# A change to a kernel

A Trainium2 kernel in raw Bass. Each change is traced through the code before it is run; then its result is given, and at the end why.

## The inputs

From the reference program:

~~~python
D_MODEL = 1024
BATCH = 1
SEQ = 256
DEPTH = 2
N_MIXERS = 2
N_LRU_LAYERS = (DEPTH + 1) // 2
N_POOL_LAYERS = DEPTH // 2
D_FF = 11 * D_MODEL // 4
D_RNN = 5 * D_MODEL // 4
LRU_HEADS = 16
LRU_HEAD_DIM = D_RNN // LRU_HEADS
CONV_WIDTH = 4
LRU_C = 8.0
POOL_WINDOWS = (2, 4, 8, 16)
POOL_GROUPS = len(POOL_WINDOWS)
POOL_GROUP_DIM = D_MODEL // POOL_GROUPS
PLE_DIM = 256
RMS_EPS = 1e-6
DA_HEADS = 4
DA_QK_DIM = 64
DA_V_DIM = 2 * DA_QK_DIM
DA_QK_WIDTH = DA_HEADS * 2 * DA_QK_DIM
DA_WIDTH = DA_HEADS * DA_V_DIM
ROPE_THETA = 500000.0
ROT_DIM = DA_QK_DIM // 4
Q_BLOCK = 128
HG_HEADS = 4
HG_K_DIM = 128
HG_V_DIM = 128
HG_K_WIDTH = HG_HEADS * HG_K_DIM
HG_V_WIDTH = HG_HEADS * HG_V_DIM
HG_CHUNK = 64
FFN_HIDDEN = -(-8 * D_MODEL // (3 * 256)) * 256
NORM_EPS = 1e-6
IN_SIZES = (DA_QK_WIDTH, DA_QK_WIDTH, DA_WIDTH,
            HG_K_WIDTH, HG_K_WIDTH, HG_K_WIDTH, HG_V_WIDTH, HG_V_WIDTH,
            D_MODEL, D_MODEL)
IN_WIDTH = sum(IN_SIZES)
def setup_inputs(seed=0):
    out = dict(first_inputs(seed))
    for name, value in second_inputs(seed + 1).items():
        if name != "x":
            out[name + "_2"] = value
    return out
def setup_inputs(seed=0):
    import zlib
    import numpy as np
    out = dict(_drawn_inputs(seed))
    spreads = {}
    factors = {'lru_b_a': 24.319,
     'lru_b_x': 8.0,
     'da_norm_2': 4.692,
     'hg_norm_2': 7.232,
     'ffn_norm_2': 2.906,
     'final_norm_2': 8.271}
    for name, (base, spread) in spreads.items():
        noise = np.random.default_rng([zlib.crc32(name.encode()), seed]).standard_normal(out[name].shape)
        drawn = base * np.exp(spread * noise) if base else spread * noise
        out[name] = __import__('jax').numpy.asarray(drawn.astype(out[name].dtype))
    for name, factor in factors.items():
        out[name] = (out[name] * factor).astype(out[name].dtype)
    return out
~~~

## The kernel

This version passes the check below. Parts that the changes do not touch are left out, as marked.

~~~python
from contextlib import ExitStack
import numpy as np
import concourse.bass as bass
from concourse import mybir
F32 = mybir.dt.float32
F32R = mybir.dt.float32r
I32 = mybir.dt.int32
U8 = mybir.dt.uint8
ALU = mybir.AluOpType
ACT = mybir.ActivationFunctionType
AX_X = mybir.AxisListType.X
P = 128
S = 256
T = S // P
D = 1024
KT = D // P
F = 2816
R = 1280
RT = R // P
HD = 80
# ... lines 21 to 23 left out
FC = 256
CH = F // FC
RAW = 3
RING = 3
AHEAD = 2
HEADS = 4
# ... lines 30 to 49 left out
POOL_M, POOL_B, POOL_S = 4096, 6144, 7168
Z, Q_B, V_B, A_QK, A_V, G_B, GATE_A, GATE_B = 2048, 4096, 5120, 6144, 8192, 9216, 10240, 12288
# ... lines 52 to 58 left out
SCRATCH = 22784
assert BAND + 2 * 2 * GT * 384 <= SCRATCH
def head_pieces():
    out = []
    for head in range(8):
        row = 0
        while row < HD:
            at = head * HD + row
# ... lines 67 to 70 left out
def build(nc, a, out):
    ctx = ExitStack()
    def sb(name, shape, dt=F32):
        return ctx.enter_context(nc.sbuf_tensor(name, shape, dt))
    def sem(name):
        return ctx.enter_context(nc.semaphore(name))
    with ctx:
# ... lines 78 to 81 left out
        xT = sb("xT", [P, RT, 2, S], F32R)
        xTh, xTl = xT[:, :, 0, :], xT[:, :, 1, :]
# ... lines 84 to 87 left out
        ident = sb("ident", [P, P])
        level_mask = sb("level_mask", [P, len(LEVELS), P], U8)
        scr = sb("scr", [P, SCRATCH])
        stat = sb("stat", [P, 132])
        rrow = sb("rrow", [P, S])
        conv_w = sb("conv_w", [P, 4, RT])
        lru_c = sb("lru_c", [P, 4, RT])
# ... lines 95 to 97 left out
        pos_i = sb("pos_i", [P, T], I32)
        rope = sb("rope", [P, 8, T, ROT])
        one_row = sb("one_row", [P, P])
        lbt = sb("lbt", [P, 12, 2, HEADS])
        psA = ctx.enter_context(nc.psum_tensor("psA", [P, 4, 512], F32))
        psD = ctx.enter_context(nc.psum_tensor("psD", [P, 4, 512], F32))
# ... lines 104 to 118 left out
        hi_ready, lo_ready, block_used = sem("hi_ready"), sem("lo_ready"), sem("block_used")
# ... lines 120 to 124 left out
        param_loaded, param_turned = sem("param_loaded"), sem("param_turned")
# ... lines 126 to 132 left out
        first_hi, first_lo = sem("first_hi"), sem("first_lo")
        turned, xTh_ready, xT_ready = sem("turned"), sem("xTh_ready"), sem("xT_ready")
# ... lines 135 to 170 left out
        for i in range(2):
            plan += [("norm", a["ffn1_norm"][i]), ("ffn", a["ffn1_w_gate"][i], a["ffn1_w_up"][i], a["ffn1_w_down"][i], 0.5)]
            plan += [("norm", a["mix_norm"][i]), ("lru",)] if i == 0 else [("pool", a["mix_norm"][i])]
            plan += [("norm", a["ffn2_norm"][i]), ("ffn", a["ffn2_w_gate"][i], a["ffn2_w_up"][i], a["ffn2_w_down"][i], 0.5)]
            plan += [("ple", a["ple_norm"][i], i)]
        for l in range(2):
            plan += [("renorm", a["attn_norm_2"][0], a["final_norm"])] if l == 0 else [("norm", a["attn_norm_2"][1])]
            plan += [("mix", l)]
            plan += [("norm", a["ffn_norm_2"][l]), ("ffn", a["w_gate_2"][l], a["w_up_2"][l], a["w_down_2"][l], 1.0)]
# ... lines 180 to 186 stand in the diff
        RENORM = [s[0] for s in plan if s[0] in ("norm", "renorm", "pool", "ple")].index("renorm")
        gains.append(a["final_norm"])
        row_gains = [s[-1] for s in plan if s[0] in ("renorm", "rescale")]
        BY_ROWS = [(0, 0), (0, 1), (1, 0), (1, 1)]
        BY_COLUMNS = [(0, 0), (1, 0), (0, 1), (1, 1)]
# ... lines 192 to 198 stand in the diff
        PROJ += [(16 + j, 16) for j in range(4)] + [(20 + j, 20) for j in range(4)]
        NP, NL = len(PROJ), len(LEVELS)
        UNITS = 2 * T
# ... lines 202 to 209 left out
        def _(sp):
# ... lines 211 to 217 left out
            def load(n_at, n, src):
                if isinstance(n_at, int):
                    if n_at == 0:
                        return
                    if n_at >= RAW + 2:
                        sp.wait_ge(lo_ready, n_at - RAW + 1)
                else:
                    sp.wait_ge(lo_ready, n_at - (RAW - 1))
                sp.dma_start(dst(n, src), src).then_inc(early_landed[n - RAW] if n in (RAW, RAW + 1) else raw_landed[n % RAW], 16)
            for stage, nxt in zip(plan, plan[1:] + [("end",)]):
                kind = stage[0]
                if kind == "ffn":
# ... lines 230 to 233 left out
                    with sp.Fori(0, (CH - 3) // 2) as j:
                        for e in range(2):
                            up = wg[:, bass.ds((2 * j + (e + 2)) * FC, FC)], wu[:, bass.ds((2 * j + (e + 2)) * FC, FC)]
                            down = wd[bass.ds((2 * j + (e + 1)) * FC, FC), :]
                            for b, src in enumerate([x.rearrange("(k p) f -> p k f", p=P) for x in (*up, down)]):
# ... lines 239 to 253 left out
                if kind == "ple":
# ... lines 255 to 267 left out
            sp.dma_start(out[0, P:2 * P, 512:D], h[:, 1, 512:D]).then_inc(stored, 16)
            sp.wait_ge(stored, 16 * 3)
        @block.gpsimd
# ... lines 271 to 285 stand in the diff
            for m, w in enumerate((a["lru_w_a"][0], a["lru_w_x"][0])):
                for head, row, tile, part, cnt in head_pieces():
                    col = head * HD - (tile - 1) * P
                    for g in range(2):
                        pool.dma_start(band[part:part + cnt, m, g, tile, col:col + HD],
                                       w[8 * g + head, row:row + cnt, :]).then_inc(band_loaded, 16)
            if row_gains:
                pool.dma_start(gain[:], row_gains[0].rearrange("(o d) -> o d", o=1).broadcast_to([P, D])).then_inc(gain_loaded, 16)
            rescaled = updates = 0
            for stage, nxt in zip(plan, plan[1:] + [("end",)]):
                kind = stage[0]
                if kind == "renorm":
                    pool.wait_ge(gain_loaded, 16 * (rescaled + 1))
                    for i, (t, c) in enumerate(BY_COLUMNS):
                        pool.wait_ge(h_ready, 2 * T * updates + i + 1)
# ... lines 301 to 306 left out
                if kind == "pool":
                    pool.wait_ge(pool_loaded, 48)
                    pool.tensor_tensor(view(POOL_B, D), view(POOL_B, D), view(POOL_S, D), ALU.mult).then_inc(rows_biased, 1)
                if kind in ("ffn", "lru", "pool", "ple", "mix", "renorm", "rescale"):
                    updates += 1
                if kind == "lru":
                    pool.wait_ge(h_ready, 2 * T * (updates + 1))
                    pool.dma_start(view(POOL_M, T, 4, S), a["c_pool"]).then_inc(pool_loaded, 16)
                    pool.dma_start(view(POOL_B, D), a["pool_b"].broadcast_to([P, D])).then_inc(pool_loaded, 16)
                    pool.dma_start(view(POOL_S, D), a["pool_scale"].broadcast_to([P, D])).then_inc(pool_loaded, 16)
                if kind == "lru" or kind == "ple" and stage[2] == 0:
                    i = 0 if kind == "lru" else 1
                    pool.wait_ge(h_ready, 2 * T * (updates + 1))
                    pool.dma_start(view(PTOK, T, S), a["p"][i].rearrange("b (t p) d -> p (b t) d", p=P)).then_inc(p_loaded, 16)
                if kind == "lru" or kind == "mix" and stage[1] == 0:
                    l = 0 if kind == "lru" else 1
                    pool.wait_ge(h_ready, 2 * T * (updates + 1))
                    pool.dma_start(view(NRM_DA, 512), a["da_norm_2"][l].rearrange("(o d) -> o d", o=1).broadcast_to([P, 512])).then_inc(mix_loaded, 16)
                    pool.dma_start(view(NRM_HG, 512), a["hg_norm_2"][l].rearrange("(o d) -> o d", o=1).broadcast_to([P, 512])).then_inc(mix_loaded, 16)
                    pool.dma_start(view(LAM, 256), a["da_lambda_2"][l].rearrange("(o i) d -> o (i d)", o=1).broadcast_to([P, 256])).then_inc(mix_loaded, 16)
        def rows_of(ps, t, c, k0=0, k1=4):
            return (ps[:, 0:P * (k1 - k0)].rearrange("p (k s) -> p k s", k=k1 - k0),
# ... lines 329 to 334 stand in the diff
        def ple_piece():
            return psA[:, 1, :].rearrange("p (k s) -> p k s", k=2), (slice(8, 10), slice(0, S))
        rec_pieces = [(psD[:, c, :].rearrange("p (k s) -> p k s", k=2), (slice(4 + 2 * c, 6 + 2 * c), slice(0, S))) for c in range(2)]
        att_pieces = [(psA[:, 2 + c, :].rearrange("p (k s) -> p k s", k=2), c) for c in range(2)]
# ... lines 339 to 344 left out
        def span(v):
            return v.rearrange("p a b -> p (a b)")
        @block.scalar
        def _(act):
            st = {"split": 0, "norm": 0, "updates": 0, "piece": 0, "ffn": 0, "step": 0, "rows": 0, "turned": 0, "gate": None, "gain": 0, "rstd": 0, "renorm": 0}
            def step(ins):
                ins.then_inc(act_step, 1)
                st["step"] += 1
            def settle():
                act.wait_ge(act_step, st["step"])
            def split(n_at, n):
# ... lines 356 to 367 left out
                act.activation(hi[:, n % RING, :], raw_of(n), ACT.Copy).then_inc(hi_ready, 1)
            def split_first():
                cs = slice(BW // 2, BW)
                act.wait_ge(raw_landed[0], 16)
                act.activation(hi[:, 0, cs], raw[:, 0, cs], ACT.Copy).then_inc(hi_ready, 1)
# ... lines 373 to 379 left out
            def piece(src, to, turns=True, nth=None):
                st["piece"] += 1
                if turns:
                    st["turned"] += 1
                    act.wait_ge(turned, st["turned"])
                x_hi = prod_hi[:, to] if isinstance(to, int) else xTh[:, to[0], to[1]]
# ... lines 386 to 392 left out
            def norm_rows(parts, n_next, early=None):
                gate, st["gate"] = st["gate"], None
                if gate:
                    gate(0, 0)
                    gate(1, 0)
                elif not early:
                    split_through(n_next)
                piece(*parts[0], nth=st["gain"])
                if gate:
                    gate(0, 1)
                piece(*parts[1], nth=st["gain"])
                if gate:
                    gate(1, 1)
                piece(*parts[2], nth=st["gain"])
                if early:
                    early()
                for part in parts[3:]:
                    piece(*part, nth=st["gain"])
                st["gain"] += 1
            def norm_stats(late=False):
                k = st["norm"]
                st["norm"] = k + 1
                act.activation(col(SPARE), eps[:, 1:2], ACT.Sqrt)
                for t in range(T):
                    for c in range(2):
                        if late:
                            act.wait_ge(h_ready, 2 * T * (st["updates"] - st["renorm"] + 1))
                        else:
                            act.wait_ge(h_ready, 2 * T * st["updates"] + 2 * t + c + 1)
# ... lines 422 to 428 left out
                if late:
                    st["rstd"] += 1
                if late and st["renorm"]:
# ... lines 432 to 435 left out
                            act.wait_ge(ssq2_ready, 2)
                        act.activation(squares[:, c, :], xn[:, t, half_of[c]], ACT.Square, accum_out=col(SSQ2 + 2 * t + c)).then_inc(ssq2_ready, 1)
                    act.wait_ge(sum2_ready, 1)
# ... lines 439 to 445 stand in the diff
            def constants(part):
                if part == 0:
                    act.wait_ge(cpos_exp, 1)
# ... lines 449 to 453 left out
                if part == 2:
                    act.wait_ge(lb_in, 1)
                    act.activation(lbt[:, 6, :, :], lbt[:, 2, :, :], ACT.Sigmoid, scale=-1.0).then_inc(lb_out, 1)
                if part == 3:
                    act.activation(lbt[:, 4, :, :], lbt[:, 3, :, :], ACT.Exp, scale=-1.0).then_inc(lb_out, 1)
                if part == 4:
                    act.wait_ge(lb_out, 2)
                    act.activation(lbt[:, 5, :, :], lbt[:, 4, :, :], ACT.Ln, bias=eps[:, 1:2]).then_inc(lb_out, 1)
# ... lines 462 to 468 stand in the diff
                if kind == "rescale":
                    norm_stats()
                    act.wait_ge(hg_ready, 2 * T + 1)
# ... lines 472 to 475 left out
                    st["updates"] += 1
                if kind == "pool":
                    norm_stats()
                    split_through(n + 1)
                    for part in pool_pieces:
                        piece(*part, nth=st["gain"])
# ... lines 482 to 484 left out
                    st["updates"] += 1
                if kind == "ffn":
                    def gate_half(used):
                        act.wait_ge(block_used, used)
                        act.activation(gate_l, psA[:, 0:2, S:2 * S], ACT.Copy).then_inc(gate_l_ready, 1)
                    def up_half(used):
                        act.wait_ge(block_used, used)
                        act.activation(up_l, psA[:, 2:4, S:2 * S], ACT.Copy).then_inc(up_l_ready, 1)
# ... lines 493 to 495 left out
                    def prod_high(c_at, c):
                        act.wait_ge(prod_ready, c_at + 1)
                        act.activation(span(prod_hi[:, c % 2]), prod[:, c % 2, :], ACT.Copy).then_inc(prod_hi_ready, 1)
                    c0 = st["ffn"] * CH
                    split_to(n)
                    gate_half(n + 1)
                    norm_stats(late=True)
# ... lines 503 to 507 left out
                    if st["ffn"] in (0, 2):
                        constants(st["ffn"] // 2)
# ... lines 510 to 549 left out
                if kind == "lru":
# ... lines 551 to 553 left out
                    def recurrent_gates(g):
                        for ft in range(g * GT, (g + 1) * GT):
                            act.wait_ge(gates_done, ft + 1)
                            act.activation(r[:, ft, :], psD[:, ft % 4, 0:S], ACT.Sigmoid, bias=lru_c[:, 1, ft:ft + 1]).then_inc(gates_ready, 1)
                            act.activation(ig[:, ft, :], psD[:, ft % 4, S:2 * S], ACT.Sigmoid, bias=lru_c[:, 2, ft:ft + 1]).then_inc(gates_ready, 1)
# ... lines 559 to 626 left out
                if kind == "mix":
# ... lines 628 to 678 left out
                    for i, (c, first) in enumerate(PROJ):
# ... lines 680 to 684 left out
                        if i in (10, 11):
                            e = i - 10
                            act.wait_ge(qk_turned, 2 * l + e + 1)
                            act.activation(view(QK_T + 1024 * e, 1024), span(psA[:, 2:4, :]), ACT.Copy).then_inc(qkT_ready, 1)
# ... lines 689 to 720 left out
                        if i >= QUERY:
# ... lines 722 to 725 left out
                            at, wide, fn = {AQ: (A_QK, 512, ACT.Copy), AK: (A_QK + 1024, 512, ACT.Copy), AV: (A_V, 512, ACT.Copy),
# ... lines 727 to 739 left out
                    act.activation(tmp2[:, 0:T * 512], span(psD[:, 0:2, :]), ACT.Square).then_inc(rec_square, 1)
# ... lines 741 to 757 left out
        def _(dve):
            st = {"split": 0, "norm": 0, "updates": 0, "piece": 0, "ffn": 0, "step": 0, "rows": 0, "update": None, "early": 2, "gain": 0, "rescaled": 0, "updated": 0, "renorm": 0, "between": None}
            def step(ins):
                ins.then_inc(dve_step, 1)
                st["step"] += 1
            def settle():
                dve.wait_ge(dve_step, st["step"])
            def split(n_at, n):
                dve.wait_ge(hi_ready, n_at if n_at is not None else n + 1)
                dve.tensor_tensor(lo[:, n % RING, :], raw_of(n), hi[:, n % RING, :].bitcast(F32), ALU.subtract).then_inc(lo_ready, 1)
# ... lines 768 to 773 left out
            def split_first(c):
                cs = slice(c * BW // 2, (c + 1) * BW // 2)
                dve.wait_ge((first_hi, hi_ready)[c], 1)
                dve.tensor_tensor(lo[:, 0, cs], raw[:, 0, cs], hi[:, 0, cs].bitcast(F32), ALU.subtract).then_inc((first_lo, lo_ready)[c], 1)
                st["split"] = c
            def first_high():
                cs = slice(0, BW // 2)
                dve.wait_ge(first_landed, 16)
                dve.tensor_copy(hi[:, 0, cs], raw[:, 0, cs]).then_inc(first_hi, 1)
            def piece(src, to, nth=None):
                st["piece"] += 1
                dve.wait_ge(xTh_ready, st["piece"])
# ... lines 786 to 792 left out
                last.then_inc(xT_ready, 1)
            def inverse_root(count, width, mean, root, v, inv, t_):
                at = lambda c: stat[:, c:c + width]
# ... lines 796 to 828 left out
            def norm_pieces_of(parts, early=None):
                update = st["update"]
                st["norm"] += 1
                st["updated"] = 0
                update(0, 0).then_inc(h_ready, 1)
                update(1, 0).then_inc(h_ready, 1)
                if st["between"] is not None:
                    split_through(st["between"])
                    st["between"] = None
                if early:
                    take_gains(0)
                    first_high()
                piece(*parts[0], nth=st["gain"])
                update(0, 1).then_inc(h_ready, 1)
                piece(*parts[1], nth=st["gain"])
                if early:
                    early(0)
                update(1, 1).then_inc(h_ready, 1)
                piece(*parts[2], nth=st["gain"])
                if early:
                    early(1)
                for part in parts[3:]:
                    piece(*part, nth=st["gain"])
                st["gain"] += 1
            def norm_stats(factor=None, row=True):
# ... lines 854 to 872 left out
                if factor is not None:
# ... lines 874 to 876 left out
                if row:
# ... lines 878 to 882 left out
            def take_row():
                st["row"] = st.get("row", 0) + 1
                dve.wait_ge(row_done, st["row"])
                dve.tensor_copy(rrow[:], psD[:, 0, 0:S]).then_inc(row_ready, 1)
                dve.wait_ge(row_ready, st["row"])
            def take_gains(i):
                cols = span(gain_col[:, gain_cols[i], :])
# ... lines 890 to 903 left out
            def diagonal_of(t):
                dve.wait_ge(ident_loaded, 16)
                return dve.tensor_scalar(turner[:, t, :], ident[:], col(RSTD + t), None, ALU.mult)
# ... lines 907 to 909 left out
            def head_norm(src, nth, root_ready, nrm, factor, to):
# ... lines 911 to 917 left out
                gains_ = scr[:, nrm:nrm + 512].unsqueeze(1).broadcast_to([P, T, 512])
                return dve.scalar_tensor_tensor(rows_, rows_, factor, gains_, ALU.mult, ALU.mult)
            dve.memset(eps[:, 0:1], EPS).then_inc(eps_ready, 1)
            dve.memset(eps[:, 1:2], 1.0).then_inc(eps_ready, 1)
            step(dve.memset(one_row[:], 1.0))
# ... lines 923 to 929 stand in the diff
                    dve.wait_ge(consts_loaded, 16 * CONSTS)
                    step(dve.tensor_copy(level_mask[:], level_words))
                    step(dve.tensor_tensor(lbt[:, 2], lbt[:, 1], lbt[:, 0], ALU.subtract))
                    settle()
                    dve.scalar_tensor_tensor(lbt[:, 3], lbt[:, 2], -1.0, lbt[:, 2], ALU.mult, ALU.max).then_inc(lb_in, 1)
# ... lines 935 to 949 left out
                    step(dve.tensor_scalar(cpos[:, 0, :], lru_c[:, 3, :], -1.0, 0.0, ALU.mult, ALU.max))
# ... lines 951 to 955 left out
                if part == 2:
                    step(dve.tensor_copy(stat[:, 10:12], pos_i[:]))
# ... lines 958 to 983 left out
                if part == 3:
                    dve.wait_ge(lb_out, 3)
                    step(dve.scalar_tensor_tensor(lbt[:, 7], lbt[:, 2], 0.0, lbt[:, 5], ALU.min, ALU.subtract))
                    step(dve.tensor_scalar(lbt[:, 8], lbt[:, 2], -1.0, 0.0, ALU.mult, ALU.min))
                    settle()
                    step(dve.tensor_tensor(lbt[:, 9], lbt[:, 8], lbt[:, 5], ALU.subtract))
                    settle()
                    step(dve.tensor_tensor(lbt[:, 10], lbt[:, 9], lbt[:, 7], ALU.subtract))
# ... lines 992 to 994 left out
                return dve.memset(col(SPARE + 1 + 2 * t + c), 0.0)
            st["update"] = loaded
            n = 0
# ... lines 998 to 1004 stand in the diff
                        st["updates"] += 1
                if kind == "rescale":
                    update = st["update"]
                    st["norm"] += 1
# ... lines 1009 to 1019 left out
                    dve.wait_ge(ssq_ready, 2 * T * st["norm"] - 2)
# ... lines 1021 to 1024 left out
                    dve.wait_ge(ssq_ready, 2 * T * st["norm"])
                    rescaled(1, 1).then_inc(row_scaled, 1)
                    st["updates"] += 1
                if kind == "pool":
# ... lines 1029 to 1034 left out
                    def biased(t, c):
                        dve.wait_ge(h_ready, 2 * T * st["updates"] + 2 * t + c + 1)
                        dve.wait_ge(rows_biased, 1)
                        dve.tensor_tensor(xn[:, t, half_of[c]], h[:, t, half_of[c]], view(POOL_B, D)[:, half_of[c]], ALU.add).then_inc(row_biased, 1)
                    st["norm"] += 1
# ... lines 1040 to 1050 left out
                    for part in pool_pieces:
                        piece(*part, nth=st["gain"])
# ... lines 1053 to 1061 left out
                if kind == "ffn":
                    both = lambda v: v.rearrange("p (f s) -> p f s", s=S)
                    def gate_sum(c_at, c):
                        dve.wait_ge(gate_l_ready, c_at + 1)
                        dve.tensor_tensor(both(sil[:, c % 2, :]), psA[:, 0:2, 0:S], gate_l, ALU.add).then_inc(gate_summed, 1)
                    def scaled_gate(c_at, c):
                        dve.wait_ge(gate_summed, c_at + 1)
                        v, row = by_row(sil[:, c % 2, :])
                        dve.tensor_tensor(v, v, row, ALU.mult).then_inc(z_ready, 1)
                    def up_sum(c_at, c):
                        dve.wait_ge(up_l_ready, c_at + 1)
                        dve.tensor_tensor(up[:, c % 2], psA[:, 2:4, 0:S], up_l, ALU.add).then_inc(up_summed, 1)
                    def gated(c_at, c):
                        dve.wait_ge(silu_ready, c_at + 1)
                        dve.wait_ge(up_summed, c_at + 1)
                        dve.tensor_tensor(prod[:, c % 2, :], sil[:, c % 2, :], span(up[:, c % 2]), ALU.mult).then_inc(prod_ready, 1)
                        dve.wait_ge(prod_hi_ready, c_at + 1)
                        dve.tensor_tensor(span(prod_lo[:, c % 2]), prod[:, c % 2, :], span(prod_hi[:, c % 2]).bitcast(F32), ALU.subtract).then_inc(prod_lo_ready, 1)
# ... lines 1080 to 1140 left out
                if kind == "lru":
# ... lines 1142 to 1150 left out
                    def rows_in(i):
                        ps, row = by_row(psA[:, i % 4, :])
                        if i < half:
                            dve.tensor_tensor(xb[:, 2 * i:2 * i + 2, 3:S + 3], ps, row, ALU.mult).then_inc(xb_ready, 1)
                        else:
                            i2 = 2 * (i - half)
                            dve.tensor_tensor(gelu[:, i2:i2 + 2, :], ps, row, ALU.mult).then_inc(gate_in, 1)
# ... lines 1158 to 1244 left out
                if kind == "mix":
# ... lines 1246 to 1252 left out
                    def take_forget(i):
                        dve.wait_ge(block_used, n)
                        ds = slice(512 * i, 512 * (i + 1))
                        ps, row = by_row(psA[:, proj_bank(i), :])
                        dve.tensor_tensor(z2[:, ds].rearrange("p (f s) -> p f s", s=S), ps, row, ALU.mult).then_inc(forget_evac, 1)
# ... lines 1258 to 1261 left out
                    def take_query(i):
                        dve.wait_ge(block_used, n)
                        ps, row = by_row(psA[:, proj_bank(i), :])
                        dve.tensor_tensor(view(Q_B + 512 * (i - FORGET), 2, S), ps, row, ALU.mult).then_inc(query_evac, 1)
# ... lines 1266 to 1446 left out
                    for part in att_pieces:
                        piece(*part)
                    split_to(n)
                    rec, o = view(LOGF, T * 512), span(psD[:, 0:2, :])
# ... lines 1451 to 1454 left out
                    for part in rec_pieces:
                        piece(*part)
# ... lines 1457 to 1461 left out
                    for t in range(T):
                        step(dve.scalar_tensor_tensor(mrg[:, t, :], ga[:, t, :], 1.0, span(psA[:, 2 * t:2 * t + 2, :]), ALU.add, ALU.mult))
                    split_through(n)
                    for t in range(T):
                        for c in range(2):
# ... lines 1467 to 1470 left out
                            if (t, c) == (1, 0):
                                piece(*merge_pieces[0])
                    piece(*merge_pieces[1])
                    piece(*merge_pieces[2])
                    split_through(n + 1)
                    piece(*merge_pieces[3])
# ... lines 1477 to 1480 left out
                    def mixed(t, c, n=n, columns=by_columns(nxt)):
                        summed(t, c, n, columns)
                        return dve.scalar_tensor_tensor(h[:, t, half_of[c]], psD[:, 2 * t + c, :], 0.5, h[:, t, half_of[c]], ALU.mult, ALU.add)
                    st["update"], st["early"] = mixed, 3
# ... lines 1485 to 1491 stand in the diff
                def high(f, k0, k1, begin=True):
                    for k in range(k0, k1):
                        for x in (xTh, xTl):
                            pe.matmul(to[:, f * S:(f + 1) * S], w_hi[:, k, f * P:(f + 1) * P], x[:, k, :],
                                      start=(begin and f == 0 and k == 0 and x is xTh), stop=False)
                def low(f, k0, k1, begin=False):
                    for k in range(k0, k1):
                        last = pe.matmul(to[:, f * S:(f + 1) * S], w_lo[:, k, f * P:(f + 1) * P], xTh[:, k, :],
                                         start=(begin and f == 0 and k == 0), stop=(f == 1 and k == KT - 1))
                    return last
# ... lines 1502 to 1519 stand in the diff
                    high(1, 0, KT)
                    pe.wait_ge(lo_ready, n_at)
                    low(0, 0, KT)
                    last = low(1, 0, KT)
                last.then_inc(block_used, 1)
            def feature_pairs(n_at, n, bank, fresh=False):
                w_hi = hi[:, n % RING, :].rearrange("p (k f) -> p k f", f=FC)
                w_lo = lo[:, n % RING, :].rearrange("p (k f) -> p k f", f=FC)
                def high(f, k0, k1, begin=True):
                    for k in range(k0, k1):
                        if k == 0 and not begin:
                            for e in range(2):
                                pe.matmul(psA[:, bank + f, e * S:(e + 1) * S], w_hi[:, k, f * P:(f + 1) * P], xT[:, k, e, :], start=False, stop=False)
                            continue
                        pe.matmul(psA[:, bank + f, :], w_hi[:, k, f * P:(f + 1) * P], xT[:, k].rearrange("p e s -> p (e s)"),
                                  start=(k == 0), stop=False)
                def low(f, k0, k1, begin=False):
                    for k in range(k0, k1):
                        last = pe.matmul(psA[:, bank + f, 0:S], w_lo[:, k, f * P:(f + 1) * P], xTh[:, k, :],
                                         start=(begin and k == 0), stop=(k == KT - 1))
                    return last
# ... lines 1541 to 1567 stand in the diff
                    pe.wait_ge(hi_ready, n_at)
                    high(0, 0, KT)
                    high(1, 0, KT)
                    pe.wait_ge(lo_ready, n_at)
                    low(0, 0, KT)
                    last = low(1, 0, KT)
                last.then_inc(block_used, 1)
            def tokens(n_at, n, to):
                w_hi = hi[:, n % RING, :].rearrange("p (k f) -> p k f", f=FC)
                w_lo = lo[:, n % RING, :].rearrange("p (k f) -> p k f", f=FC)
                pe.wait_ge(hi_ready, n_at)
                for t in range(T):
                    for k in range(KT):
                        for x in (xTh, xTl):
                            pe.matmul(to[:, t * FC:(t + 1) * FC], x[:, k, t * P:(t + 1) * P], w_hi[:, k, :],
                                      start=(t == 0 and k == 0 and x is xTh), stop=False)
                pe.wait_ge(lo_ready, n_at)
                for t in range(T):
                    for k in range(KT):
                        last = pe.matmul(to[:, t * FC:(t + 1) * FC], xTh[:, k, t * P:(t + 1) * P], w_lo[:, k, :],
                                         start=False, stop=(t == 1 and k == KT - 1))
                last.then_inc(block_used, 1)
            def share(n, x_hi, x_lo, to, t, cs, first, final, terms=(0, 1, 2)):
                w_hi = hi[:, n % RING, :].rearrange("p (k f) -> p k f", f=D)
                w_lo = lo[:, n % RING, :].rearrange("p (k f) -> p k f", f=D)
                ts = slice(t * P, (t + 1) * P)
                for k in range(2):
                    for e in terms:
                        x, w = ((x_hi, w_hi), (x_lo, w_hi), (x_hi, w_lo))[e]
# ... lines 1597 to 1600 left out
            def contract(n_at, n, x_hi, x_lo, to, first=False, final=False):
                pe.wait_ge(hi_ready, n_at)
                for t in range(T):
                    share(n, x_hi, x_lo, to, t, (0, 1), first, False, (0, 1))
                pe.wait_ge(lo_ready, n_at)
# ... lines 1606 to 1608 left out
            def contract_last(n, x, y, to, first=False, y_ready_at=None, nxt=None, late=False):
                if nxt and by_columns(nxt):
                    st["turns"] = turns_of(nxt, 2 * T * (st["updates"] + 1))
                    if late:
                        pe.wait_ge(hi_ready, n + 1)
                        for t, c in ((0, 0), (1, 0), (0, 1)):
                            share(n, *x, to, t, (c,), first, False, (0, 1))
                        pe.wait_ge(lo_ready, n + 1)
# ... lines 1617 to 1620 left out
                    pe.wait_ge(lo_ready, n + 2)
                    if y_ready_at is not None:
                        pe.wait_ge(prod_lo_ready, y_ready_at)
                    share(n + 1, *y, to, 0, (0,), False, True).then_inc(rows_done, 1)
                    share(n + 1, *y, to, 1, (0,), False, True).then_inc(rows_done, 1)
                    if late:
                        share(n, *x, to, 1, (1,), first, False).then_inc(block_used, 1)
                    st["turns"](0)
# ... lines 1629 to 1635 stand in the diff
                share(n, *x, to, 1, (0,), first, False)
                pe.wait_ge(lo_ready, n + 2)
                if y_ready_at is not None:
# ... lines 1639 to 1643 left out
            def xT_rows(k):
                return xTh[:, k:k + 2], xTl[:, k:k + 2]
            def xT_pieces(k):
                st["piece"] += k
                pe.wait_ge(xT_ready, st["piece"])
            def xTh_pieces(k):
                pe.wait_ge(xTh_ready, st["piece"] + k)
# ... lines 1651 to 1657 stand in the diff
                    else:
                        pe.wait_ge(h_ready, ready + i + 1)
                    for ps, (ks, ts) in parts[i:] if i == 3 else parts[i:i + 1]:
# ... lines 1661 to 1663 left out
                return turns
            def row_of_scales():
                st["norm"] += 1
                pe.wait_ge(turner_ready, T * st["norm"])
# ... lines 1668 to 1670 left out
            def turn_gains(i):
# ... lines 1672 to 1676 left out
                pe.transpose(psD[:, 3, 0:rows_in.shape[0]], rows_in, ident[0:rows_in.shape[0], 0:rows_in.shape[0]]).then_inc(gains_turned, 1)
# ... lines 1678 to 1684 left out
            for stage, nxt in zip(plan, plan[1:] + [("end",)]):
                kind = stage[0]
                if kind == "norm" and n == 0:
                    turn_gains(0)
                    st["turns"] = turns_of(stage, None)
                    st["turns"](0)
                    st["turns"](1)
                    warm(6)
                    st["turns"](2)
                if kind == "pool":
                    windows = view(POOL_M, T, 4, S)
                    st["norm"] += 1
                    for t in range(T):
                        pe.wait_ge(h_ready, 2 * T * st["updates"] + 2 * (t + 1))
                        pe.wait_ge(turner_ready, T * (st["norm"] - 1) + t + 1)
                        for k in range(KT):
                            to = psA[:, k // 2, (k % 2) * S + t * P:(k % 2 + 1) * S]
# ... lines 1702 to 1705 left out
                    pe.wait_ge(lo_ready, n + 1)
                    w_hi, w_lo = (v[:, n % RING, :].rearrange("p (k f) -> p k f", f=FC) for v in (hi, lo))
                    st["turns"] = turns_of(nxt, 2 * T * (st["updates"] + 1))
# ... lines 1709 to 1723 stand in the diff
                    def down(n_at, n, c_at, c, first=False):
                        pe.wait_ge(prod_lo_ready, c_at)
                        contract(n_at, n, prod_hi[:, c % 2], prod_lo[:, c % 2], psD, first)
                    def gates(n_at, n, c_at, fresh=False):
                        pe.wait_ge(gate_summed, c_at)
                        feature_pairs(n_at, n, 0, fresh)
                    def ups(n_at, n, c_at):
                        pe.wait_ge(up_summed, c_at)
# ... lines 1732 to 1739 stand in the diff
                    if st["ffn"] == 0:
                        turn_gains(1)
                    ups(n + 4, n + 3, c0 + 1)
                    if st["ffn"] == 0:
# ... lines 1744 to 1755 left out
                    if nxt[0] == "ple":
                        pe.wait_ge(gate_summed, c0 + CH)
                        pe.wait_ge(p_loaded, 16 * (nxt[2] + 1))
                        for t in range(T):
                            for k in range(2):
                                last = turn(psA[:, 1, k * S + t * P:k * S + (t + 1) * P], view(PTOK, T, S), k, t)
                        last.then_inc(turned, 1)
                    x, y = ((prod_hi[:, c % 2], prod_lo[:, c % 2]) for c in (CH - 2, CH - 1))
                    contract_last(n + 2, x, y, psD, y_ready_at=c0 + CH, nxt=nxt)
                    n += 4
                    st["ffn"] += 1
                if kind == "lru":
                    half = R // FC
                    band, xc = view(BAND, 2, 2, GT, 384), view(L_XC, RT, S)
# ... lines 1770 to 1781 left out
                    for i in range(2 * half):
                        if 4 <= i < 4 + half:
                            pe.wait_ge(xb_ready, i - 3)
                        elif i >= 4 + half:
                            pe.wait_ge(gate_in, i - 3 - half)
                        features(n + 1, n, psA[:, i % 4, :], fresh=(i == 0))
# ... lines 1788 to 1803 left out
                if kind == "ple":
                    xT_pieces(1)
                    pe.wait_ge(lo_ready, n + 1)
                    share(n, *xT_rows(KT), psA, 0, (0, 1), True, True)
                    st["turns"](3)
                    share(n, *xT_rows(KT), psA, 1, (0, 1), True, True).then_inc(block_used, 1)
# ... lines 1810 to 1818 left out
                if kind == "mix":
# ... lines 1820 to 1824 left out
                    def pair(i):
                        k0 = (NL + 1) * l
                        pe.wait_ge(scaled_ready, k0 + i + 2)
                        if i < 0:
                            pe.wait_ge(query_evac, 2 * l + 2)
                        if i >= 0:
                            pe.wait_ge(pair_taken, k0 + i + 1)
# ... lines 1832 to 1922 left out
                    pe.wait_ge(lo_ready, n + 1)
# ... lines 1924 to 1930 left out
                    share(n, prod_hi[:, 1], prod_lo[:, 1], psA, 1, (0, 1), False, True).then_inc(block_used, 1)
# ... lines 1932 to 1944 left out
                    pe.wait_ge(lo_ready, n + 1)
# ... lines 1946 to 1991 left out
~~~

## The check

Each version is built for the chip and then run in the instruction-level simulator with its race detector on. The run must end, and the outputs must be finite and agree with the reference within bounds. A version can fail by a data race, a semaphore race, a deadlock, NaN or inf, wrong values, a read of memory that it has not written, or a refusal by the build. The simulator fills memory that was never written with NaN and refuses most reads of bytes that still belong to an earlier tile.

## Change 1, to the kernel above

~~~diff
--- before.py
+++ after.py
@@ -180,7 +180,7 @@
         plan += [("rescale", a["final_norm_2"])]
         BLOCKS = {"norm": 0, "renorm": 0, "rescale": 0, "ffn": 3 * CH, "lru": 2 * R // FC + R // (2 * P), "pool": 1, "ple": KT // 2 + 1,
                   "mix": 6 * D // FC + 8}
-        CONSTS = 11
+        CONSTS = 3
         TOTAL = sum(BLOCKS[s[0]] for s in plan)
         POOL_AT = sum(BLOCKS[s[0]] for s in plan[:[s[0] for s in plan].index("pool")])
         gains = [s[1] for s in plan if s[0] in ("norm", "renorm", "pool", "ple")]
@@ -192,7 +192,8 @@
         def by_columns(nxt):
             return nxt[0] in ("norm", "renorm", "ple")
         gain_rows = scr[0:KT, POOL_B:POOL_B + P], scr[0:(len(gains) - 1) * KT, POOL_S:POOL_S + P]
-        param_rows = scr[0:RT, POOL_B + P:POOL_B + 2 * P]
+        NPAR = 8 * RT + 4 * HEADS
+        param_rows = scr[0:NPAR, POOL_B + P:POOL_B + 2 * P]
         gain_cols = slice(0, 1), slice(1, len(gains))
         FF, FB, QB, IB, AQ, AK, AV, GB_ = 8, 10, 6, 12, 0, 2, 4, 14
         PROJ = [(c + j, c) for c in (FF, FB, QB, AQ, AK, AV, IB, GB_) for j in range(2)]
@@ -271,15 +272,17 @@
         def _(pool):
             band = view(BAND, 2, 2, GT, 384)
             pool.memset(scr[:, BAND:BAND + 2 * 2 * GT * 384], 0.0).then_inc(band_zeroed, 1)
+            pool.dma_start(param_rows[0:4 * RT, :], a["lru_conv_w"][0].rearrange("k (f p) -> (k f) p", p=P)).then_inc(param_loaded, 16)
+            for i, v in enumerate((a["lru_conv_b"], a["lru_b_a"], a["lru_b_x"], a["lru_a_param"])):
+                pool.dma_start(param_rows[(4 + i) * RT:(5 + i) * RT, :], v[0].rearrange("(f p) -> f p", p=P)).then_inc(param_loaded, 16)
+            for l in range(2):
+                for e in range(2):
+                    at = 8 * RT + (2 * l + e) * HEADS
+                    pool.dma_start(param_rows[at:at + HEADS, :], a["hg_lb_logits_2"][e, l, :].rearrange("(f p) -> f p", p=P)).then_inc(param_loaded, 16)
             for i, g in enumerate(gains[1:]):
                 pool.dma_start(gain_rows[1][i * KT:(i + 1) * KT, :], g.rearrange("(k p) -> k p", p=P)).then_inc(gains_loaded, 16)
             for t_, src in ((level_words, a["c_level"]), (rope_in[:], a["c_freq"]),
-                            (pos_i[:], a["positions_2"].rearrange("b (t p) -> p (b t)", p=P)),
-                            (conv_w[:], a["lru_conv_w"][0].rearrange("k (f p) -> p k f", p=P)),
-                            (lru_c[:, 0, :], a["lru_conv_b"][0].rearrange("(f p) -> p f", p=P)),
-                            (lru_c[:, 1, :], a["lru_b_a"][0].rearrange("(f p) -> p f", p=P)),
-                            (lru_c[:, 2, :], a["lru_b_x"][0].rearrange("(f p) -> p f", p=P)),
-                            *((lbt[:, l, e, :], a["hg_lb_logits_2"][e, l, :].rearrange("(f p) -> p f", p=P)) for l in range(2) for e in range(2))):
+                            (pos_i[:], a["positions_2"].rearrange("b (t p) -> p (b t)", p=P))):
                 pool.dma_start(t_, src, allow_slow_non_contiguous=True).then_inc(consts_loaded, 16)
             pool.wait_ge(band_zeroed, 1)
             pool.wait_ge(hi_ready, RAW + 2)
@@ -329,6 +332,7 @@
                     (slice(4 * c + k0, 4 * c + k1), slice(t * P, (t + 1) * P)))
         norm_pieces = [rows_of(psA[:, 0, :], 0, 0), rows_of(psA[:, 2, :], 1, 0), rows_of(psD[:, 0, :], 0, 1),
                        rows_of(psA[:, 3, :], 1, 1, 0, 2), rows_of(psA[:, 2, :], 1, 1, 2, 4)]
+        first_pieces = [rows_of(psD[:, 2, :], 0, 0)] + norm_pieces[1:]
         ple_pieces = [rows_of(psD[:, 2 * t + c, :], t, c) for t, c in BY_COLUMNS]
         merge_pieces = [rows_of(psA[:, 2 * t + c, :], t, c) for t, c in BY_ROWS]
         pool_pieces = [(psA[:, q, :].rearrange("p (k s) -> p k s", k=2), (slice(2 * q, 2 * q + 2), slice(0, S))) for q in range(4)]
@@ -439,7 +443,6 @@
                     act.activation(stat[:, ROOT2:ROOT2 + 2], stat[:, SUM2:SUM2 + 2], ACT.Sqrt, bias=eps[:, 0:1], scale=1.0 / D).then_inc(rms2_ready, 1)
             act.dma_start(gain_rows[0], gains[0].rearrange("(k p) -> k p", p=P)).then_inc(first_gain_loaded, 16)
             act.dma_start(ident[:], a["c_ident"]).then_inc(ident_loaded, 16)
-            act.dma_start(param_rows, a["lru_a_param"][0].rearrange("(k p) -> k p", p=P)).then_inc(param_loaded, 16)
             act.wait_ge(eps_ready, 2)
             act.activation(col(SPARE), eps[:, 1:2], ACT.Copy)
             n = 0
@@ -462,7 +465,7 @@
             for stage, nxt in zip(plan, plan[1:] + [("end",)]):
                 kind = stage[0]
                 if kind in ("norm", "renorm"):
-                    norm_rows(norm_pieces, n + 1, split_first if n == 0 else None)
+                    norm_rows(norm_pieces if n else first_pieces, n + 1, None if n else split_first)
                     if kind == "renorm":
                         st["renorm"] = 1
                         st["updates"] += 1
@@ -923,7 +926,9 @@
             def constants(part):
                 if part == 0:
                     dve.wait_ge(param_turned, 1)
-                    step(dve.tensor_copy(lru_c[:, 3, :], psD[:, 2, 0:RT]))
+                    step(dve.tensor_copy(span(lru_c), psD[:, 2, 4 * RT:8 * RT]))
+                    step(dve.tensor_copy(span(conv_w), psD[:, 2, 0:4 * RT]))
+                    step(dve.tensor_copy(lbt[:, 0:2].rearrange("p a b c -> p (a b c)"), psD[:, 2, 8 * RT:NPAR]))
                     settle()
                     dve.scalar_tensor_tensor(cpos[:, 0, :], lru_c[:, 3, :], -1.0, lru_c[:, 3, :], ALU.mult, ALU.max).then_inc(cpos_exp, 1)
                 if part == 1:
@@ -998,7 +1003,7 @@
             for stage, nxt in zip(plan, plan[1:] + [("end",)]):
                 kind = stage[0]
                 if kind in ("norm", "renorm"):
-                    norm_pieces_of(norm_pieces, split_first if n == 0 else None)
+                    norm_pieces_of(norm_pieces if n else first_pieces, None if n else split_first)
                     if kind == "renorm":
                         st["renorm"] = 1
                         st["rescaled"] += 1
@@ -1485,7 +1490,7 @@
                     st["updates"] += 1
         @block.tensor
         def _(pe):
-            st = {"norm": 0, "piece": 0, "ffn": 0, "updates": 0, "row": 0, "turns": None}
+            st = {"norm": 0, "piece": 0, "ffn": 0, "updates": 0, "row": 0, "turns": None, "turn_late": False}
             def features(n_at, n, to, fresh=False):
                 w_hi = hi[:, n % RING, :].rearrange("p (k f) -> p k f", f=FC)
                 w_lo = lo[:, n % RING, :].rearrange("p (k f) -> p k f", f=FC)
@@ -1502,18 +1507,28 @@
                 if fresh:
                     pe.wait_ge(lo_ready, n_at)
                     xTh_pieces(2)
+                    if st["turn_late"]:
+                        pe.wait_ge(xT_ready, st["piece"] + 1)
                     low(0, 0, 4, True)
+                    if st["turn_late"]:
+                        st["turns"](2)
+                        st["turn_late"] = False
                     low(1, 0, 4, True)
                     xT_pieces(2)
                     high(0, 0, 4, False)
                     st["turns"](3)
                     high(1, 0, 4, False)
-                    for k0, k1 in ((4, 6), (6, 8)):
-                        xT_pieces(1 if k0 == 6 else 2)
-                        high(0, k0, k1)
-                        high(1, k0, k1)
-                        low(0, k0, k1)
-                        last = low(1, k0, k1)
+                    xTh_pieces(2)
+                    low(0, 4, 6)
+                    low(1, 4, 6)
+                    xT_pieces(2)
+                    high(0, 4, 6)
+                    high(1, 4, 6)
+                    xT_pieces(1)
+                    high(0, 6, 8)
+                    high(1, 6, 8)
+                    low(0, 6, 8)
+                    last = low(1, 6, 8)
                 else:
                     pe.wait_ge(hi_ready, n_at)
                     high(0, 0, KT)
@@ -1541,27 +1556,49 @@
                 if fresh and n:
                     pe.wait_ge(lo_ready, n_at)
                     xTh_pieces(2)
+                    if st["turn_late"]:
+                        pe.wait_ge(xT_ready, st["piece"] + 1)
                     low(0, 0, 4, True)
+                    if st["turn_late"]:
+                        st["turns"](2)
+                        st["turn_late"] = False
                     low(1, 0, 4, True)
                     xT_pieces(2)
                     high(0, 0, 4, False)
                     st["turns"](3)
                     high(1, 0, 4, False)
+                    xTh_pieces(2)
+                    low(0, 4, 6)
+                    low(1, 4, 6)
+                    xT_pieces(2)
+                    high(0, 4, 6)
+                    high(1, 4, 6)
+                    xT_pieces(1)
+                    high(0, 6, 8)
+                    high(1, 6, 8)
+                    low(0, 6, 8)
+                    last = low(1, 6, 8)
+                elif fresh:
+                    pe.wait_ge(first_hi, 1)
+                    xTh_pieces(2)
+                    for e in range(2):
+                        if e:
+                            xT_pieces(2)
+                        for f in range(2):
+                            if e and f:
+                                st["turns"](3)
+                            for k in range(4):
+                                pe.matmul(psA[:, bank + f, e * S:(e + 1) * S], w_hi[:, k, f * P:(f + 1) * P], xT[:, k, e, :],
+                                          start=(e == 0 and k == 0), stop=False)
+                    pe.wait_ge(first_lo, 1)
+                    low(0, 0, 4)
+                    low(1, 0, 4)
                     for k0, k1 in ((4, 6), (6, 8)):
                         xT_pieces(1 if k0 == 6 else 2)
+                        pe.wait_ge(hi_ready, 1)
                         high(0, k0, k1)
                         high(1, k0, k1)
-                        low(0, k0, k1)
-                        last = low(1, k0, k1)
-                elif fresh:
-                    for k0, k1 in ((0, 4), (4, 6), (6, 8)):
-                        xT_pieces(1 if k0 == 6 else 2)
-                        pe.wait_ge(hi_ready if k0 else first_hi, 1)
-                        high(0, k0, k1)
-                        if k0 == 0:
-                            st["turns"](3)
-                        high(1, k0, k1)
-                        pe.wait_ge(lo_ready if k0 else first_lo, 1)
+                        pe.wait_ge(lo_ready, 1)
                         low(0, k0, k1)
                         last = low(1, k0, k1)
                 else:
@@ -1629,7 +1666,10 @@
                     share(n + 1, *y, to, 0, (1,), False, True).then_inc(rows_done, 1)
                     st["turns"](1)
                     share(n + 1, *y, to, 1, (1,), False, True).then_inc(block_used, 1)
-                    st["turns"](2)
+                    if late:
+                        st["turn_late"] = True
+                    else:
+                        st["turns"](2)
                     return
                 pe.wait_ge(lo_ready, n + 1)
                 share(n, *x, to, 0, (0, 1), first, False)
@@ -1651,7 +1691,7 @@
             def turn(to, rows_, k, t):
                 return pe.transpose(to, rows_[:, t, k * P:(k + 1) * P], ident[:])
             def turns_of(nxt, ready):
-                parts = ple_pieces if nxt[0] == "ple" else norm_pieces
+                parts = ple_pieces if nxt[0] == "ple" else first_pieces if ready is None else norm_pieces
                 def turns(i):
                     if ready is None:
                         pe.wait_ge(x_loaded[i], 16)
@@ -1709,15 +1749,19 @@
                     for t, c in BY_COLUMNS:
                         for g in (2 * c, 2 * c + 1):
                             if t == 0:
-                                xT_pieces(1)
+                                xTh_pieces(1)
                             to = psD[:, 2 * t + g // 2, (g % 2) * FC:(g % 2 + 1) * FC]
-                            for k in range(2):
-                                for e, (x, w) in enumerate(((xTh, w_hi), (xTh, w_lo), (xTl, w_hi))):
-                                    last = pe.matmul(to, x[:, 2 * g + k, t * P:(t + 1) * P], w[:, 2 * g + k, :],
-                                                     start=(k == 0 and e == 0), stop=(k == 1 and e == 2))
+                            for x in (xTh, xTl):
+                                if t == 0 and x is xTl:
+                                    xT_pieces(1)
+                                for k in range(2):
+                                    for w in (w_hi, w_lo) if x is xTh else (w_hi,):
+                                        last = pe.matmul(to, x[:, 2 * g + k, t * P:(t + 1) * P], w[:, 2 * g + k, :],
+                                                         start=(k == 0 and x is xTh and w is w_hi), stop=(k == 1 and x is xTl))
                         last.then_inc(block_used if (t, c) == (1, 1) else rows_done, 1)
-                        if (t, c) != (0, 0):
+                        if (t, c) in ((1, 0), (0, 1)):
                             st["turns"](t + 2 * c - 1)
+                    st["turn_late"] = True
                     n += 1
                 if kind == "ffn":
                     c0 = st["ffn"] * CH
@@ -1732,8 +1776,8 @@
                         feature_pairs(n_at, n, 2)
                     feature_pairs(n + 1, n, 0, fresh=True)
                     if st["ffn"] == 0:
-                        pe.wait_ge(param_loaded, 16)
-                        pe.transpose(psD[:, 2, 0:RT], param_rows, ident[0:RT, 0:RT]).then_inc(param_turned, 1)
+                        pe.wait_ge(param_loaded, 16 * 9)
+                        pe.transpose(psD[:, 2, 0:NPAR], param_rows, ident[0:NPAR, 0:NPAR]).then_inc(param_turned, 1)
                     feature_pairs(n + 2, n + 1, 2)
                     gates(n + 3, n + 2, c0 + 1)
                     row_of_scales()
~~~

### Trace

1. Diff in order, facts only.
 - CONSTS goes from 11 to 3, so waits on consts_loaded drop to 48.
 - NPAR = 8*RT + 4*HEADS. param_rows grows from 10 to NPAR partitions, columns 6272 to 6399 of scr.
 - Pool: row loads on param_loaded replace eight strided loads on consts_loaded.
 - first_pieces: piece 0 moves from psA bank 0 to psD bank 2.
 - Scalar: the old param load goes, and norm_rows picks first_pieces at n = 0.
 - Vector: constants(0) copies lru_c, conv_w and lbt from psD bank 2, and norm_pieces_of picks first_pieces.
 - Tensor features and feature_pairs: optional late turns(2), and low(4..6) before high(4..6). The n = 0 path is split into e = 0 and e = 1.
 - contract_last and pool: turns(2) is deferred through turn_late. Pool matmuls begin on xTh alone.
 - ffn 0: param_loaded wait of 144, and a transpose of NPAR rows.

2. Constant counts. The old list held level, freq, positions, conv_w, three lru_c rows and four lbt rows, which is 11. Three remain, so 16*3 is the exact total. The new param loads number 1 + 4 + 4 = 9, and `pe.wait_ge(param_loaded, 16 * 9)` asks for every increment. A partial sum cannot satisfy it.

3. Are all transposed rows written? RT = 10 and HEADS = 4, so NPAR = 96. The conv load fills rows 0..39, and the four vectors fill 40..49, 50..59, 60..69 and 70..79. The lbt loads start at 80, 84, 88 and 92, four rows each, ending at 95. The transpose input is [96,128], the identity is 96 by 96, and the output is psD[:, 2, 0:96], 384 bytes of a 2 KiB bank. No row is unwritten.

4. Do the copies match the layouts? `span(lru_c)` is 40 columns ordered (index, f), taking 40..79: conv_b, b_a, b_x, a_param at indices 0..3. These are the indices that the Sigmoid biases (1, 2) and cpos (3) read. conv_w is [P,4,10] ordered (k, f), matching "(k f) p". For lbt, row 80 + (2l+e)*4 + f lands at lbt[l,e,f], loaded from `[e, l, :]` as the deleted line did. All agree.

5. Who orders the new writers of lru_c, conv_w and lbt with their readers? The copies are steps, then `settle()`, then the instruction with `.then_inc(cpos_exp, 1)`. Scalar waits `cpos_exp, 1` in constants(0), before the lru stage. Vector reads lbt in its later constants part, behind that settle. Printed readers are covered.

6. Does the wider param_rows meet other bytes? gain_rows[0] ends at column 6271 and gain_rows[1] starts at 7168. The band is 2*2*5*384 = 7680 columns; it cannot end before 6272 from a nonnegative start. The unordered gains loads at 7168 put its start past 7295, clear of 6399. A tile spanning all partitions of these columns would have struck the old ten rows too.

7. Is psD bank 2 free for the first piece? turn_gains writes psD bank 3, piece 2 uses psD bank 0, and the other pieces use psA 2 and 3. The param transpose writes bank 2 after feature_pairs(fresh), which has collected all five xT pieces, so piece 0 has been read. The body of warm(6) is left out; its target bank is not printed. Later `down` writes to bank 2 wait for prod_lo_ready, a Vector increment; the placement of constants(0) is in left-out lines.

8. The n = 0 path. After `xTh_pieces(2)`, e = 0 writes psA banks 0 and 1, columns 0..255, with start at k = 0. Could Vector still be reading piece 0 there? No: it reads psD bank 2, and piece 1 is in psA bank 2. At e = 1, after `xT_pieces(2)`, columns 256..511 begin without start; the Trainium skill's PSUM page says a clear bit makes that matmul overwrite, and start at e = 0 cleared the whole bank. turns(3) rewrites psA 2 and 3 after the same xT wait. k = 0..3 needs first_hi and first_lo; k = 4..7 waits hi_ready and lo_ready. Pieces total 2 + 2 + 1 = 5.

9. Reordered n > 0 path. Pieces 2 and 3 cover k = 4,5 for both token tiles; `xTh_pieces(2)` after two taken waits for four, enough for low(4,6), which uses xTh alone. xT_pieces(2) then precedes high. None of these start a bank, because k is at least 4. The last instruction stays low(1,6,8), with stop at k = 7.

10. Deferred turns(2): formerly its h_ready wait put Vector's piece 0 behind the PE, since update(0,1) follows piece 0. Now low(0,0,4,True) starts psA bank 0 before that. Is piece 0 still being read? `pe.wait_ge(xT_ready, st["piece"] + 1)` stands in front and replaces the lost order. low(1) follows turns(2). turns(2) targets psD bank 0, whose update(0,0) precedes the awaited h_ready. Whether a left-out gate or summed reads psA bank 0 is not shown.

11. Can the deferral deadlock? PE now waits lo_ready and xT piece 1 before turns(2). Vector's piece 0 needs updates (0,0) and (1,0) and turns(0), all issued. A lo split placed after the pieces would already hang, because turns(3) stood behind that lo_ready wait; printed norm_pieces_of puts `between` before piece 0. Scalar's piece 1 needs turns(1), already issued. The cycle does not form.

12. Is every deferred turn consumed? pool is followed by norm and ffn, whose first PE block is feature_pairs with fresh and n > 0; it issues turns(2) and clears the flag. The printed ffn contract_last lacks late, so it turns at once. Late call sites are left out; lru, if late, also has a norm and fresh block next.

13. Pool matmuls. For t = 0 each g waits one xTh piece, runs k = 0,1 with hi and lo weights, then takes one xT piece for xTl. Six products per g remain, starting at (k 0, xTh, w_hi) and stopping at (k 1, xTl). Output is psD while Vector reads psA. turns(0) follows (1,0), when k 0..3 is spent; turns(1) follows (0,1), after pool piece 2 is taken. This closes too.

14. Forecast: the riskiest new access is low(0) into psA bank 0 ahead of turns(2), closed by the xT_ready wait on piece + 1. Counts and layouts agree. Residual doubt lies in left-out lines, chiefly the bank of warm. A pass is expected.

Verdict before the run: it passes the check (chance of passing: 80 in 100).

### Result

The version passed the check. It also gave the right result on a Trainium2 chip.

## Why change 1 passed

A near version failed with a data race:

~~~text
PsumBankConflict: PSUM bank conflict (core 0): PE WRITE(psA) and the earlier DVE READ(psA) both use PSUM bank 0, partitions 0-31, and nothing orders them: the earlier instruction is DVE instruction #468 and engine PE is only synchronized with DVE instructions through #464.
[cut]
~~~

From that version to this one:

~~~diff
--- before.py
+++ after.py
@@ -1508,4 +1508,6 @@
                     pe.wait_ge(lo_ready, n_at)
                     xTh_pieces(2)
+                    if st["turn_late"]:
+                        pe.wait_ge(xT_ready, st["piece"] + 1)
                     low(0, 0, 4, True)
                     if st["turn_late"]:
@@ -1555,4 +1557,6 @@
                     pe.wait_ge(lo_ready, n_at)
                     xTh_pieces(2)
+                    if st["turn_late"]:
+                        pe.wait_ge(xT_ready, st["piece"] + 1)
                     low(0, 0, 4, True)
                     if st["turn_late"]:
~~~

The risky spot is the deferral of `st["turns"](2)`. Vector's first piece reads `norm_pieces[0]`, which lies in psA bank 0. The fresh block's `low(0, 0, 4, True)` starts a new result in that same bank.

Before the change, `st["turns"](2)` came first and waited `pe.wait_ge(h_ready, ready + i + 1)` with i = 2. The third increment comes from `update(0, 1)`, which Vector issues after `piece(*parts[0], ...)`, so PE could not reach the bank early. With the call deferred, `low(0, ...)` has only `lo_ready` and `xTh_pieces(2)` in front of it. Vector itself waits on xTh_ready inside `piece`, so that count does not cover Vector's own read.

The line that holds it is `pe.wait_ge(xT_ready, st["piece"] + 1)`: `piece` raises xT_ready at `last.then_inc(xT_ready, 1)`.

The near version lacks only this wait, and its message reports a PE write and a DVE read of psA bank 0 with PE synchronized through #464 but not #468. That #468 belongs to the first piece is likely; the message names no source line, nor which of the two functions wrote. The deciding rule, ordered use of a bank by two engines, comes from the message; the Trainium skill's PSUM page states it too.

The trace in hindsight. Step 10 decided it: it met the exact pair the near version's message reports and closed it with the right wait.

Step 10 is false in "put Vector's piece 0 behind the PE". The h_ready wait held the PE behind Vector's piece 0.

The result settles the doubts left open in step 7 (bank of `warm`, place of constants(0)), step 10 (other readers of psA bank 0) and step 12 (late call sites), as far as the check and the chip run reach. Step 6 inferred the band's place from its size and the gains loads, since the constant BAND is left out. Step 11 considered a split after all the pieces, not one between them, and the Scalar gate lines it would need are left out; the run ended, so no such hang occurred.

To carry over. When a call is moved later on one engine, list the semaphore waits inside it and check which earlier reads of a PSUM bank those waits were ordering for the instructions that now run ahead of it.
